# A change to a kernel

A Trainium2 kernel in raw Bass. Each change is traced through the code before it is run; then its result is given, and at the end why.

## The inputs

From the reference program:

~~~python
D_MODEL = 1024
BATCH = 1
SEQ = 512
DEPTH = 1
GMLP_WIDTH = 512
GMLP_GROUPS = 4
GMLP_GROUP_DIM = GMLP_WIDTH // GMLP_GROUPS
CHUNK = 128
ATTN_PATTERNS = ((128, 1), (512, 4), (2048, 16))
N_ATTN_GROUPS = len(ATTN_PATTERNS)
HEADS_PER_GROUP = 4
HEAD_DIM = 128
ATTN_GROUP_WIDTH = HEADS_PER_GROUP * HEAD_DIM
ATTN_WIDTH = N_ATTN_GROUPS * ATTN_GROUP_WIDTH
ROPE_DIM = HEAD_DIM // 4
ROPE_THETA = 500000.0
N_BRANCHES = 2
D_FF = 4 * D_MODEL
D_IN = 2 * GMLP_WIDTH + 3 * ATTN_WIDTH + N_BRANCHES * D_MODEL
NORM_EPS = 1e-6
MASK_VALUE = -1e30
DEPTH_2 = 2
CHUNK_2 = 64
N_MIXERS = 4
N_A = len(range(0, DEPTH_2, N_MIXERS))
N_B = len(range(1, DEPTH_2, N_MIXERS))
N_C = len(range(2, DEPTH_2, N_MIXERS))
N_D = len(range(3, DEPTH_2, N_MIXERS))
EPS = 1e-6
Q_BLOCK = 128
MLA_HEADS = 16
MLA_NOPE = 64
MLA_ROPE = 32
MLA_QK = MLA_NOPE + MLA_ROPE
MLA_V = 64
MLA_Q_RANK = 384
MLA_KV_RANK = 256
ROPE_BASE = 10000.0
ML_HEADS = 4
ML_QK = D_MODEL // 8
ML_V = D_MODEL // 4
def setup_inputs(seed=0):
    out = dict(first_inputs(seed))
    for name, value in second_inputs(seed + 1).items():
        if name != "x":
            out[name + "_2"] = value
    return out
def setup_inputs(seed=0):
    import zlib
    import numpy as np
    out = dict(_drawn_inputs(seed))
    spreads = {}
    factors = {'b_gate': 8.0,
     'ln_v_bias': 4.227,
     'norm_mix_2': 4.472,
     'norm_ffn_2': 3.105,
     'mla_q_norm_2': 8.0,
     'mla_kv_norm_2': 8.0,
     'mla_q_gain_2': 8.0,
     'mla_k_gain_2': 8.0,
     'mlstm_head_norm_2': 8.0}
    for name, (base, spread) in spreads.items():
        noise = np.random.default_rng([zlib.crc32(name.encode()), seed]).standard_normal(out[name].shape)
        drawn = base * np.exp(spread * noise) if base else spread * noise
        out[name] = __import__('jax').numpy.asarray(drawn.astype(out[name].dtype))
    for name, factor in factors.items():
        out[name] = (out[name] * factor).astype(out[name].dtype)
    return out
~~~

## The kernel

This version passes the check below. Parts that the changes do not touch are left out, as marked.

~~~python
from contextlib import ExitStack
import concourse.bass as bass
from concourse import mybir
P = 128
S = 512
D = 1024
NT = S // P
KD = D // P
UC = 2048
GW = 512
NG = 3
NH = 4
# ... lines 13 to 18 left out
LH, LQK, LV = 4, 128, 256
# ... lines 20 to 31 left out
MUL, ADD, SUB, MAXOP, BYP = ALU.mult, ALU.add, ALU.subtract, ALU.max, ALU.bypass
class Count:
    def __init__(self, handle):
        self.sem, self.base = handle, 0
    def at(self, n):
        return self.base + n
    def passed(self, n):
        self.base += n
# ... lines 40 to 49 left out
def mm3(pe, out, ah, al, bh, bl, start, stop):
    pe.matmul(out, ah, bh, start=start, stop=False)
    pe.matmul(out, ah, bl, start=False, stop=False)
    return pe.matmul(out, al, bh, start=False, stop=stop)
def plan_units(A):
# ... lines 55 to 65 left out
    at = {}
# ... lines 67 to 91 left out
        at[name] = len(units)
# ... lines 93 to 95 left out
        at[name] = len(units)
# ... lines 97 to 118 left out
    hq, hv = LH * LQK, LH * LV
    for h in range(LH):
# ... lines 121 to 129 left out
def build(nc, A, out, stop_after=99):
    with ExitStack() as ctx:
        def sb(name, shape, dt=F32):
            return ctx.enter_context(nc.sbuf_tensor(name, shape, dt))
        def count(name):
            return Count(ctx.enter_context(nc.semaphore(name)))
        units, at = plan_units(A)
# ... lines 137 to 143 left out
        RAW = sb("raw_weights", [P, 2, UC])
        WH = sb("weights_hi", [P, 2, UC], F32R)
        WL = sb("weights_lo", [P, 2, UC], F32R)
        NTH = sb("norm_T_hi", [P, KD, S], F32R)
        NTL = sb("norm_T_lo", [P, KD, S], F32R)
        AH = sb("act_T_hi", [P, 8, S], F32R)
        AL = sb("act_T_lo", [P, 8, S], F32R)
        X = sb("residual", [P, NT, D])
        IDENT = sb("ident", [P, P])
        MASK = sb("masks", [P, NG, MW], BF16)
        CM = sb("chunk_masks", [P, 2, S])
        COLS = sb("gain_columns", [P, 10, KD])
# ... lines 156 to 163 stand in the diff
        NACOL = SM[:, 416:432].rearrange("p (t h) -> p t h", t=NT)
        PS = ctx.enter_context(nc.psum_tensor("psum", [P, 8, 512], F32))
        (C_PRE, C_MLP, C_N0, C_F0, C_N1, C_F1, C_HEAD, C_GATE) = range(8)
        C_MISC, NCOL = 9, 9 * KD + QR // P + KVR // P
        def col(which, k):
            return COLS[:, which, k:k + 1]
# ... lines 170 to 175 left out
        stage_ld = count("stage_params_landed")
        c_cast = count("masks_cast")
# ... lines 178 to 182 left out
        tp = count("transposed")
        th = count("T_hi_made")
        tl = count("T_lo_made")
        ev = count("psum_evacuated")
        v1 = count("vector_step")
# ... lines 188 to 205 left out
        a1 = count("act_step")
        bcd = count("rows_broadcast")
        norm_counts = (sq, smk, xn, a1, ms, rt, rs, tp, th, tl)
# ... lines 209 to 217 left out
        def split_hi(act, u):
# ... lines 219 to 222 left out
            act.activation(WH[:, u % 2, 0:c], RAW[:, u % 2, 0:c], ACT.Copy).then_inc(w_hi, 1)
        def split_lo(dve, u):
            dve.wait_ge(w_hi, u + 1)
            c = units[u].cols
            dve.tensor_tensor(WL[:, u % 2, 0:c], RAW[:, u % 2, 0:c],
                              WH[:, u % 2, 0:c].bitcast(F32), SUB).then_inc(w_lo, 1)
# ... lines 229 to 233 left out
        def group_T(pe, u, off, step, kt, bank, srch, srcl, k0=0, width=S, ready=None):
            for k in range(kt):
                if ready:
                    ready(pe, k)
                w = slice(off + k * step, off + k * step + P)
                mm = mm3(pe, PS[:, bank, 0:width], WH[:, u % 2, w], WL[:, u % 2, w],
                         srch[:, k0 + k, :], srcl[:, k0 + k, :], k == 0, k == kt - 1)
            return mm.then_inc(gemm, 1)
        def group_N(pe, u, off, step, n, kt, out_ap, t, srch, srcl, k0=0, ready=None):
            for k in range(kt):
                if ready:
                    ready(pe, k)
                w = slice(off + k * step, off + k * step + n)
                tt = slice(t * P, t * P + P)
                mm = mm3(pe, out_ap, srch[:, k0 + k, tt], srcl[:, k0 + k, tt],
                         WH[:, u % 2, w], WL[:, u % 2, w], k == 0, k == kt - 1)
            return mm.then_inc(gemm, 1)
        def init_stage():
            rows = SCR[:, 4096:4096 + P]
            with nc.Block() as block:
                @block.sync
                def _(sp):
# ... lines 256 to 258 left out
                    sp.wait_ge(stage_ld.sem, 10 * 16)
                    load_unit(sp, 1)
                    sp.dma_start(MRAW, A["c_masks"]).then_inc(c_cast.sem, 16)
                    sp.dma_start(CM[:, :, :], A["c_cm"]).then_inc(c_cast.sem, 16)
                    sp.wait_ge(param.sem, 2 * 16)
                @block.scalar
                def _(act):
                    for row, v in ((8 * C_PRE, A["norm_mix_pre"][0]), (8 * C_MLP, A["norm_mlp_pre"][0]),
# ... lines 267 to 271 left out
                        act.dma_start(rows[row:row + n, :], v.rearrange("(k p) -> k p", p=P)).then_inc(stage_ld.sem, 16)
                    split_hi(act, 0)
                @block.tensor
                def _(pe):
                    pe.wait_ge(stage_ld.sem, 10 * 16)
                    pe.wait_ge(param.sem, 2 * 16)
                    pe.transpose(PS[:, 0, 0:NCOL], rows[0:NCOL, :], IDENT[0:NCOL, 0:NCOL]).then_inc(tp.sem, 1)
                @block.vector
                def _(dve):
                    split_lo(dve, 0)
                    dve.wait_ge(tp.sem, 1)
                    dve.tensor_copy(COLS[:, :, :].rearrange("p a k -> p (a k)")[:, 0:NCOL], PS[:, 0, 0:NCOL]).then_inc(v1.sem, 1)
            param.passed(32)
            stage_ld.passed(10 * 16)
            v1.passed(1); tp.passed(1)
        def norm_steps(which, bank0):
            XN = SCR[:, 0:NT * D].rearrange("p (t d) -> p t d", t=NT)
            ssum, mean, root, rstd = (SM[:, i * NT:i * NT + NT] for i in range(4))
            sq, smk, xn, a1, ms, rt, rs, tp, th, tl = (c.copy() for c in norm_counts)
            for c, n in zip(norm_counts, (2, 2, 2, 2, 1, 1, 1, KD, KD, KD)):
                c.passed(n)
            def bank(k):
                return PS[:, (bank0 + k) % 8, :]
            def norm_act(act):
# ... lines 296 to 301 left out
                for t in (1, 3):
                    act.activation(XN[:, t, :], X[:, t, :], ACT.Copy, scale=rstd[:, t:t + 1]).then_inc(a1.sem, 1)
                for k in range(KD):
                    act.wait_ge(tp.sem, tp.at(k + 1))
                    act.activation(NTH[:, k, :], bank(k), ACT.Copy,
                                   scale=col(which, k)).then_inc(th.sem, 1)
            def norm_dve(dve):
                for t in (2, 3):
                    dve.tensor_tensor_reduce(XN[:, t, :], X[:, t, :], X[:, t, :], 1.0, 0.0, MUL, ADD,
# ... lines 311 to 313 left out
                dve.tensor_scalar(mean, ssum, 1.0 / D, EPS, MUL, ADD).then_inc(ms.sem, 1)
# ... lines 315 to 319 left out
                for k in range(KD):
                    dve.wait_ge(th.sem, th.at(k + 1))
                    dve.scalar_tensor_tensor(NTL[:, k, :], bank(k), col(which, k),
                                             NTH[:, k, :].bitcast(F32), MUL, SUB).then_inc(tl.sem, 1)
            def norm_pe(pe):
                for t in range(NT):
                    if t % 2 == 0:
                        pe.wait_ge(xn.sem, xn.at(t // 2 + 1))
                    else:
                        pe.wait_ge(a1.sem, a1.at(t // 2 + 1))
                    for k in range(KD):
                        mm = pe.transpose(bank(k)[:, t * P:t * P + P], XN[:, t, k * P:k * P + P], IDENT[:, :])
                        if t == NT - 1:
                            mm.then_inc(tp.sem, 1)
# ... lines 334 to 336 left out
        def gmlp():
# ... lines 338 to 350 left out
            with nc.Block() as block:
                @block.sync
                def _(sp):
                    sp.dma_start(LG, A["ln_v_gain"][0:1, :].to_broadcast([P, GW])).then_inc(stage_ld.sem, 16)
                    sp.dma_start(LB, A["ln_v_bias"][0:1, :].to_broadcast([P, GW])).then_inc(stage_ld.sem, 16)
                    sp.dma_start(WS, A["w_spatial"][0].rearrange("g t s -> t g s")).then_inc(stage_ld.sem, 16)
                    sp.dma_start(BS, A["b_spatial"].to_broadcast([P, 4, P])).then_inc(stage_ld.sem, 16)
# ... lines 358 to 360 left out
                def _(pe):
                    norm_pe(pe)
                    for j in range(2):
                        u = u0 + j
                        pe.wait_ge(w_lo, u + 1)
                        for t in range(NT):
                            group_N(pe, u, 0, 256, 256, KD, PS[:, 4 + t, 256 * j:256 * j + 256], t, NTH, NTL,
                                    ready=ready if j == t == 0 else None)
                    for j in range(2):
                        pe.wait_ge(w_lo, u0 + 2 + j + 1)
                        for c in range(2):
                            group_T(pe, u0 + 2 + j, c * P, 256, KD, 2 * j + c, NTH, NTL)
                    pe.wait_ge(stage_ld.sem, stage_ld.at(64))
                    pe.wait_ge(ev.sem, ev.at(4))
                    for g in range(4):
                        mm = pe.transpose(PS[:, 4, g * P:g * P + P], WS[:, g, :], IDENT[:, :])
                    mm.then_inc(tp.sem, 1)
                    pe.wait_ge(v1.sem, v1.at(6))
                    for g in range(4):
# ... lines 380 to 382 left out
                        mm.then_inc(tp.sem, 1)
                @block.scalar
                def _(act):
# ... lines 386 to 388 left out
                    for t in range(NT):
                        act.wait_ge(gemm, g0 + 4 + t + 1)
                        act.activation(VG[:, t, :], PS[:, 4 + t, :], ACT.Gelu_apprx_tanh).then_inc(ev.sem, 1)
                    split_hi(act, u0 + 3)
                    for g in range(4):
# ... lines 394 to 397 left out
                        act.activation(UT[:, g, :], PS[:, g, :], ACT.Gelu_apprx_tanh).then_inc(ev.sem, 1)
                    split_hi(act, u0 + 4)
                    for g in range(4):
                        act.wait_ge(xn.sem, xn.at(g + 1))
                        act.activation(AH[:, g, :], TMP[:, g, :], ACT.Copy).then_inc(th.sem, 1)
                @block.vector
                def _(dve):
# ... lines 405 to 407 left out
                    for t in range(NT):
                        dve.wait_ge(ev.sem, ev.at(t + 1))
# ... lines 410 to 415 left out
                    dve.tensor_scalar(ve, mv[:, :, 1], EPS, None, ADD).then_inc(v1.sem, 1)
                    split_lo(dve, u0 + 3)
                    dve.wait_ge(c_cast.sem, c_cast.at(32))
# ... lines 419 to 422 left out
                    for t in range(NT):
                        mm = dve.tensor_scalar(VG[:, t, :], VG[:, t, :], mv[:, t, 0:1], rstd[:, t:t + 1], SUB, MUL)
                    mm.then_inc(v1.sem, 1)
                    dve.wait_ge(v1.sem, v1.at(4))
                    dve.wait_ge(stage_ld.sem, stage_ld.at(64))
                    dve.tensor_tensor(VG, VG, LG.unsqueeze(1).to_broadcast([P, NT, GW]), MUL).then_inc(v1.sem, 1)
                    dve.wait_ge(tp.sem, tp.at(1))
# ... lines 430 to 432 left out
                    dve.tensor_tensor(VG, VG, LB.unsqueeze(1).to_broadcast([P, NT, GW]), ADD).then_inc(v1.sem, 1)
                    split_lo(dve, u0 + 4)
                    for g in range(4):
                        dve.wait_ge(tp.sem, tp.at(g + 2))
                        dve.wait_ge(ev.sem, ev.at(4 + g + 1))
                        v = PS[:, (5, 6, 7, 4)[g], :].rearrange("p (c t) -> p c t", c=NT)
                        dve.tensor_tensor(TMP[:, g, :].rearrange("p (c t) -> p c t", c=NT), v,
                                          BS[:, g, :].unsqueeze(1).to_broadcast([P, NT, P]), ADD).then_inc(a1.sem, 1)
                        dve.wait_ge(a1.sem, a1.at(g + 1))
                        dve.tensor_tensor(TMP[:, g, :], TMP[:, g, :], UT[:, g, :], MUL).then_inc(xn.sem, 1)
                    for g in range(4):
                        dve.wait_ge(th.sem, th.at(g + 1))
                        dve.tensor_tensor(AL[:, g, :], TMP[:, g, :], AH[:, g, :].bitcast(F32), SUB).then_inc(tl.sem, 1)
            smk.passed(1); c_cast.passed(32)
            stage_ld.passed(64); ev.passed(8); tp.passed(5); v1.passed(6); rt.passed(1)
            ms.passed(4); xn.passed(4); th.passed(4); tl.passed(4); bcd.passed(1); a1.passed(4)
        def dilated():
# ... lines 450 to 471 left out
            with nc.Block() as block:
                @block.sync
                def _(sp):
                    sp.dma_start(COS, A["c_cos1"]).then_inc(stage_ld.sem, 16)
                    sp.dma_start(SIN, A["c_sin1"]).then_inc(stage_ld.sem, 16)
# ... lines 477 to 479 left out
                def _(pe):
                    def fill(h, f):
# ... lines 482 to 485 left out
                        if n >= 2:
                            pe.wait_ge(ev.sem, ev.at(n - 1))
# ... lines 488 to 518 left out
                    def values(h, t):
                        i, js = NT * h + t, tiles(t)
                        if t == 0:
                            pe.wait_ge(ev.sem, ev.at(NFILL * (h + 1)))
# ... lines 523 to 539 left out
                    for h in range(NH):
                        more = h + 1 < NH
                        for t in range(NT):
# ... lines 543 to 545 left out
                            else:
                                pe.wait_ge(w_lo, ug + t // 2 + 1)
                                pe.wait_ge(ev.sem, ev.at(NFILL * NH + t - 1))
# ... lines 549 to 559 left out
                def _(act):
                    def evac(h, f):
# ... lines 562 to 566 left out
                        if f < 6:
                            act.activation(QK[:, h % 2, f // 2, f % 2, :], bank, ACT.Copy).then_inc(ev.sem, 1)
                        elif f < 8:
                            act.activation(VN[:, h % 2, 2 * (f - 6):2 * (f - 6) + 2, 0:256],
                                           bank.rearrange("p (t e) -> p t e", t=2), ACT.Copy).then_inc(ev.sem, 1)
                        else:
                            act.activation(VN[:, h % 2, :, 256:384], bank.rearrange("p (t e) -> p t e", t=NT),
                                           ACT.Copy).then_inc(ev.sem, 1)
                    def store(h):
                        act.wait_ge(otd.sem, otd.at(h + 1))
                        act.activation(AH[:, 4 + h, :], PS[:, 6, :], ACT.Copy).then_inc(th.sem, 1)
                    for f in range(NFILL):
                        evac(0, f)
                    for h in range(NH):
                        more = h + 1 < NH
                        for t in range(NT):
# ... lines 583 to 590 left out
                            for b in (0, 2):
                                act.wait_ge(ptr.sem, ptr.at(3 * i + b + 1))
                                w = min(512, m - 512 * b)
                                act.activation(PT[:, 512 * b:512 * b + w], PS[:, 2 + b, 0:w], ACT.Copy).then_inc(pte.sem, 1)
# ... lines 595 to 597 left out
                            else:
# ... lines 599 to 601 left out
                                act.activation(GATE[:, t, :], PS[:, (NFILL * NH + t) % 2, :], ACT.Copy).then_inc(ev.sem, 1)
                    store(NH - 1)
                @block.vector
                def _(dve):
                    def behind(h, f):
# ... lines 607 to 613 left out
                        dve.wait_ge(ev.sem, ev.at(NFILL * h + f + 1))
# ... lines 615 to 619 left out
                        dve.tensor_tensor(z, z, R1, ADD).then_inc(ropes.sem, 1)
                        dve.wait_ge(ropes.sem, ropes.at(r + 1))
                    def store(h):
                        dve.wait_ge(th.sem, th.at(h + 1))
                        dve.tensor_tensor(AL[:, 4 + h, :], PS[:, 6, :], AH[:, 4 + h, :].bitcast(F32), SUB).then_inc(tl.sem, 1)
                    dve.wait_ge(stage_ld.sem, stage_ld.at(32))
                    for f in range(NFILL):
                        behind(0, f)
                    for h in range(NH):
                        more = h + 1 < NH
                        for t in range(NT):
# ... lines 631 to 633 left out
                            for g in range(NG):
# ... lines 635 to 637 left out
                                dve.tensor_tensor_reduce(SB[:, o:o + w], PS[:, 2 + g, 0:w], MASK[:, g, m0:m0 + w],
                                                         1.0, -3.0e38, ADD, MAXOP, mx[:, g:g + 1]).then_inc(smk.sem, 1)
                                o += w
                            dve.wait_ge(smk.sem, smk.at(NG * (i + 1)))
                            dve.tensor_reduce(mall, mx, AX.X, MAXOP).then_inc(a1.sem, 1)
                            dve.wait_ge(a1.sem, a1.at(i + 1))
# ... lines 644 to 665 left out
        def gates():
# ... lines 667 to 669 left out
            with nc.Block() as block:
# ... lines 671 to 675 left out
                def _(pe):
                    n = 4
                    for j in range(2):
                        for q in range(0 if j else 2, 4):
                            u = u0 + 6 * j + q
                            pe.wait_ge(w_lo, u + 1)
                            for c in range(2):
                                if n >= 8:
                                    pe.wait_ge(ev.sem, ev.at(n - 8 + 1 if n - 8 < 8 else 8))
                                group_T(pe, u, c * P, 256, KD, n % 8, NTH, NTL)
                                n += 1
                        for b in range(2):
                            u = u0 + 6 * j + 4 + b
                            pe.wait_ge(w_lo, u + 1)
                            for c in range(4):
                                pe.wait_ge(ev.sem, ev.at(8 * j + 4 * b + c + 1))
# ... lines 692 to 813 left out
        def ffn(which, name, up, down, gain, last=False):
# ... lines 815 to 824 left out
            with nc.Block() as block:
# ... lines 826 to 874 left out
                def hi(act, i, d):
# ... lines 876 to 878 left out
                    act.activation(WH[:, u % 2, :], RAW[:, u % 2, :], ACT.Copy).then_inc(w_hi, 1)
                @block.scalar
                def _(act):
                    norm_act(act)
                    with act.Fori(0, NF) as i:
                        for d in range(2):
                            hi(act, i, d)
                            for f in (2 * d, 2 * d + 1):
# ... lines 887 to 891 left out
                                act.activation(AH[:, f, :], HS[:, f, :], ACT.Copy).then_inc(fh.sem, 1)
                        for d in range(2, 4):
                            hi(act, i, d)
                def lo(dve, i, d):
                    u = u0 + d + 1
                    dve.wait_ge(w_hi, i * 4 + (u + 1))
                    dve.tensor_tensor(WL[:, u % 2, :], RAW[:, u % 2, :], WH[:, u % 2, :].bitcast(F32),
                                      SUB).then_inc(w_lo, 1)
                @block.vector
                def _(dve):
# ... lines 902 to 905 left out
                    with dve.Fori(0, NF) as i:
                        for d in range(2):
                            lo(dve, i, d)
                            for f in (2 * d, 2 * d + 1):
                                dve.wait_ge(fh.sem, i * 4 + fh.at(f + 1))
                                dve.tensor_tensor(AL[:, f, :], HS[:, f, :], AH[:, f, :].bitcast(F32), SUB).then_inc(fl.sem, 1)
                        for d in range(2):
                            lo(dve, i, 2 + d)
                            for t in range(NT):
                                dve.wait_ge(gemm, i * per_step + (gb + 4 + 4 * d + t + 1))
                                z = ACC[:, t, 512 * d:512 * d + 512]
                                dve.tensor_tensor(z, PS[:, t, :], z, ADD).then_inc(acc_s.sem, 1)
# ... lines 918 to 925 left out
            with nc.Block() as block:
# ... lines 927 to 933 left out
                def _(dve):
                    dve.wait_ge(stage_ld.sem, stage_ld.at(16))
# ... lines 936 to 938 left out
                    dve.tensor_scalar(mean, ssum, 1.0 / D, EPS, MUL, ADD).then_inc(ms.sem, 1)
# ... lines 940 to 943 left out
                    for t in range(NT):
                        dve.scalar_tensor_tensor(X[:, t, :], TMP[:, t, :], rstd[:, t:t + 1], X[:, t, :], MUL, ADD).then_inc(resid.sem, 1)
            resid.passed(NT); stage_ld.passed(16); sq.passed(NT)
            ms.passed(1); rt.passed(1); rs.passed(1); v1.passed(NT)
        def mla_down():
# ... lines 949 to 956 left out
            with nc.Block() as block:
                loads(block, u0, u0 + 3)
                @block.tensor
                def _(pe):
# ... lines 961 to 970 left out
                    for k in range(5):
# ... lines 972 to 978 left out
                        mm.then_inc(tp.sem, 1)
                @block.scalar
                def _(act):
# ... lines 982 to 997 left out
                    for k in range(5):
                        act.wait_ge(tp.sem, tp.at(k + 1))
                        act.activation(AH[:, k, :], PS[:, k, :], ACT.Copy, scale=col(C_MISC, k)).then_inc(th.sem, 1)
                @block.vector
                def _(dve):
# ... lines 1003 to 1006 left out
                    dve.tensor_scalar(mean[:, 0:4], ssum[:, 0:4], 1.0 / QR, EPS, MUL, ADD).then_inc(ms.sem, 1)
# ... lines 1008 to 1015 left out
                    dve.tensor_scalar(mean[:, 4:8], ssum[:, 4:8], 1.0 / KVR, EPS, MUL, ADD).then_inc(ms.sem, 1)
# ... lines 1017 to 1021 left out
                    for k in range(5):
                        dve.wait_ge(th.sem, th.at(k + 1))
                        dve.scalar_tensor_tensor(AL[:, k, :], PS[:, k, :], col(C_MISC, k),
                                                 AH[:, k, :].bitcast(F32), MUL, SUB).then_inc(tl.sem, 1)
            sq.passed(8); ms.passed(2); rt.passed(2); rs.passed(2); xn.passed(12)
            tp.passed(5); th.passed(5); tl.passed(5)
        def mla():
# ... lines 1029 to 1073 left out
            order = fills[0] + fills[1] + heads01
# ... lines 1075 to 1081 left out
            for job in order:
# ... lines 1083 to 1089 left out
            with nc.Block() as block:
                @block.sync
                def _(sp):
                    sp.dma_start(ROPE, A["c_rope2"]).then_inc(stage_ld.sem, 16)
                    for j, name in enumerate(("mla_q_gain_2", "mla_k_gain_2")):
                        sp.dma_start(G[:, j, :], A[name][0:1, MNOPE:MQK].to_broadcast([P, MROPE])).then_inc(stage_ld.sem, 16)
# ... lines 1096 to 1101 left out
                def _(pe):
                    def job(what):
                        m = idx[what]
                        if m >= 2:
                            pe.wait_ge(ev.sem, ev.at(emptied[m - 2]))
                            if order[m - 2][0] == "out":
                                pe.wait_ge(tl.sem, tl.at(order[m - 2][1] + 1))
# ... lines 1109 to 1117 left out
                        elif kind == "tr":
# ... lines 1119 to 1122 left out
                            mm.then_inc(tp.sem, 1)
                        else:
# ... lines 1125 to 1127 left out
                            mm.then_inc(tp.sem, 1)
                    def scores(n):
                        pe.wait_ge(ev.sem, ev.at(emptied[idx[("tr", 1, n)]]))
# ... lines 1131 to 1137 left out
                    def turn(n):
                        pe.wait_ge(pex.sem, pex.at(4 * n + 4))
                        for c in range(3):
                            q = 3 * n + c
                            if c == 0 and n:
                                pe.wait_ge(a1.sem, a1.at(n))
# ... lines 1144 to 1150 left out
                    def values(n):
                        pe.wait_ge(pte.sem, pte.at(2 * n + 2))
                        pe.wait_ge(a1.sem, a1.at(n + 1))
# ... lines 1154 to 1177 left out
                def _(act):
                    def empty(what):
                        m = idx[what]
                        src = PS[:, bank(m), :]
                        if what[0] == "q":
                            g, t = what[1:]
                            act.wait_ge(gemm, gb + 8 * g + t + 1)
                            act.activation(QK[:, g % 2, 0, t, :, :].rearrange("p h e -> p (h e)"), src[:, 0:384], ACT.Copy).then_inc(ev.sem, 1)
                        elif what[0] == "kv":
# ... lines 1187 to 1189 left out
                            act.activation(QK[:, g % 2, 1, t, :, 0:MNOPE], kv[:, :, 0:MNOPE], ACT.Copy).then_inc(ev.sem, 1)
                            act.activation(VN[:, g % 2, t, :, :], kv[:, :, MNOPE:MNOPE + MV], ACT.Copy).then_inc(ev.sem, 1)
                        elif what[0] == "tr":
                            j, h = what[1:]
                            act.wait_ge(tp.sem, tp.at(turned[m]))
                            act.activation((QT, KT)[j][:, h % 2, :], src[0:MQK, :], ACT.Copy, scale=GC[:, j:j + 1]).then_inc(ev.sem, 1)
                        else:
                            act.wait_ge(tp.sem, tp.at(turned[m]))
                            act.activation(NTH[:, what[1], :], src, ACT.Copy).then_inc(ev.sem, 1)
                    def squares(g, j):
# ... lines 1200 to 1204 left out
                        act.wait_ge(ev.sem, ev.at(emptied[idx[("kv" if j else "q", g, NT - 1)]]))
# ... lines 1206 to 1238 left out
                    for n in range(MH):
# ... lines 1240 to 1243 left out
                        for k in (0, 2):
# ... lines 1245 to 1248 left out
                            act.activation(PT[:, 4 * k * P:w * P], PS[:, 3 + (3 * n + k) % 2, 0:(w - 4 * k) * P], ACT.Copy).then_inc(pte.sem, 1)
# ... lines 1250 to 1264 left out
                def _(dve):
                    def shared_rope(g):
                        if g >= 2:
                            dve.wait_ge(tp.sem, tp.at(turned[idx[("tr", 1, 4 * g - 5)]]))
                        dve.tensor_copy(QK[:, g % 2, 1, :, :, MNOPE:MQK], KR.unsqueeze(2).to_broadcast([P, NT, 4, MROPE])).then_inc(xn.sem, 1)
                    def sums(g, j):
                        dve.wait_ge(sq.sem, sq.at(2 * g + j + 1))
                        dve.tensor_reduce(ssum[:, 16 * j:16 * j + 16], SQ.rearrange("p (r e) -> p r e", e=MQK), AX.X, ADD).then_inc(ms.sem, 1)
                    def means(g):
                        dve.wait_ge(ms.sem, ms.at(3 * g + 2))
                        dve.tensor_scalar(mean, ssum, 1.0 / MQK, EPS, MUL, ADD).then_inc(ms.sem, 1)
# ... lines 1276 to 1281 left out
                    def rotate(g):
# ... lines 1283 to 1289 left out
                        for j in range(2):
                            x1, x2 = QK[:, g % 2, j, :, :, 64:80], QK[:, g % 2, j, :, :, 80:96]
                            dve.tensor_tensor(x1, RT[:, 4 * j], RT[:, 4 * j + 1], SUB).then_inc(ropes.sem, 1)
                            dve.tensor_tensor(x2, RT[:, 4 * j + 2], RT[:, 4 * j + 3], ADD).then_inc(ropes.sem, 1)
                    def mask(n):
                        if n:
                            dve.wait_ge(ptr.sem, ptr.at(3 * n))
                        for t in S_AT:
# ... lines 1298 to 1300 left out
                            dve.tensor_tensor_reduce(SB[:, off[t]:off[t] + w], PS[:, b, c:c + w], CM[:, 0, S - w:S], 1.0, -3.0e38,
                                                     ADD, MAXOP, mx[:, t:t + 1]).then_inc(smk.sem, 1)
# ... lines 1303 to 1311 left out
                    def out_lo(pair):
                        m = idx[("out", pair)]
                        dve.wait_ge(ev.sem, ev.at(emptied[m]))
                        dve.tensor_tensor(NTL[:, pair, :], PS[:, bank(m), :], NTH[:, pair, :].bitcast(F32), SUB).then_inc(tl.sem, 1)
# ... lines 1316 to 1319 left out
                    dve.wait_ge(stage_ld.sem, stage_ld.at(48))
# ... lines 1321 to 1334 left out
                    for n in range(MH):
# ... lines 1336 to 1339 left out
                        dve.tensor_copy(PT[:, 4 * P:8 * P], PS[:, 3 + (3 * n + 1) % 2, :]).then_inc(a1.sem, 1)
# ... lines 1341 to 1358 left out
            stage_ld.passed(48); tl.passed(8); ropes.passed(16); tp.passed(turned[-1]); ev.passed(emptied[-1])
            for s in (smk, sc, pex):
                s.passed(4 * MH)
            ptr.passed(3 * MH); pte.passed(2 * MH)
            for s in (a1, ond, pvd, smx, rcp):
                s.passed(MH)
            xn.passed(4); sq.passed(8); ms.passed(12); rt.passed(4); rs.passed(4); v1.passed(9); fs.passed(4); fr.passed(32)
        def mlstm():
            u0 = at["mlstm"]
            gb = groups_total[u0 - 1]
            NTRI = NT * (NT + 1) // 2
            HS = SCR[:, 0:4096].rearrange("p (t e) -> p t e", t=NT)
            OG = SCR[:, 4096:8192].rearrange("p (t e) -> p t e", t=NT)
            QK = SCR[:, 8192:10240].rearrange("p (b j s) -> p b j s", b=2, j=2)
            VN = SCR[:, 10240:12288].rearrange("p (b t e) -> p b t e", b=2, t=NT)
            ZB = SCR[:, 12288:13568]
# ... lines 1375 to 1381 stand in the diff
            S_AT = {3: (2, 0), 2: (3, 0), 0: (3, 3 * P), 1: (4, 0)}
            order = [("f", 0, f) for f in range(6)]
            for h in range(LH):
                order += [("f", h + 1, f) for f in range(2) if h + 1 < LH]
                order += [("out", 2 * h - 2 + i) for i in range(2) if h]
                order += [("f", h + 1, f) for f in range(2, 6) if h + 1 < LH]
            order += [("out", 2 * LH - 2 + i) for i in range(2)]
            idx = {job: m for m, job in enumerate(order)}
            def groups_behind(h, f):
                return gb + 10 * h + (2, 4, 5, 6, 8, 10)[f]
            norm_act, norm_dve, norm_pe, ready = norm_steps(C_N1, 0)
            with nc.Block() as block:
                @block.sync
# ... lines 1395 to 1401 stand in the diff
                @block.tensor
                def _(pe):
                    norm_pe(pe)
                    def job(what):
                        m = idx[what]
                        bank = m % 2
                        if m >= 2:
                            pe.wait_ge(ev.sem, ev.at(m - 1))
                            if order[m - 2][0] == "out":
                                pe.wait_ge(tl.sem, tl.at(order[m - 2][1] + 1))
                        if what[0] == "f":
# ... lines 1413 to 1415 left out
                            if f // 2 == 1:
                                group_T(pe, u, (f % 2) * KD * P, P, KD, bank, NTH, NTL)
                            else:
                                for i in range(2):
                                    group_N(pe, u, 0, LV, LV, KD, PS[:, bank, i * LV:i * LV + LV], 2 * (f % 2) + i, NTH, NTL,
# ... lines 1421 to 1427 left out
                    def scores(h):
                        pe.wait_ge(ev.sem, ev.at(idx[("f", h, 3)] + 1))
# ... lines 1430 to 1447 left out
                    def values(h):
# ... lines 1449 to 1451 left out
                            pe.wait_ge(ond.sem, ond.at(h))
                        for t in range(NT):
                            for j in range(t + 1):
                                mm = pe.matmul(PS[:, 6 + t // 2, (t % 2) * LV:(t % 2) * LV + LV],
                                               PT[:, off[t] + j * P:off[t] + j * P + P], VN[:, h % 2, j, :],
                                               start=j == 0, stop=j == t)
# ... lines 1458 to 1468 stand in the diff
                    for t in range(NT):
                        for c, r in ((0, RNA), (4, RNM)):
                            mm = pe.transpose(PS[:, 6, 8 * t + c:8 * t + c + 4], r[:, t * P:t * P + P], IDENT[0:LH, 0:LH])
                    mm.then_inc(tp.sem, 1)
                    for f in range(3, 6):
                        job(("f", 0, f))
                    pe.wait_ge(v1.sem, v1.at(11))
                    for h in range(LH):
                        more = h + 1 < LH
# ... lines 1478 to 1492 left out
                    for i in range(2):
                        job(("out", 2 * LH - 2 + i))
                @block.scalar
                def _(act):
                    norm_act(act)
                    def empty(what):
                        m = idx[what]
                        bank = PS[:, m % 2, :]
                        if what[0] == "f":
# ... lines 1502 to 1505 left out
                            two = slice(2 * (f % 2), 2 * (f % 2) + 2)
                            pair = bank.rearrange("p (t e) -> p t e", t=2)
                            if f < 2:
                                act.activation(VN[:, h % 2, two, :], pair, ACT.Copy).then_inc(ev.sem, 1)
                            elif f < 4:
                                act.activation(QK[:, h % 2, f - 2, :], bank, ACT.Copy, scale=(1.0, float(LQK) ** -0.5)[f - 2]).then_inc(ev.sem, 1)
                            else:
                                act.activation(OG[:, two, LV * h:LV * h + LV], pair, ACT.Sigmoid).then_inc(ev.sem, 1)
                        else:
                            k = what[1]
# ... lines 1516 to 1522 stand in the diff
                        act.activation(row, row, ACT.Tanh, scale=1.0 / CAP).then_inc(a1.sem, 1)
                    act.wait_ge(a1.sem, a1.at(3))
                    act.activation(LF, LF, ACT.Exp, scale=-CAP).then_inc(a1.sem, 1)
                    act.wait_ge(a1.sem, a1.at(4))
                    act.activation(LF, LF, ACT.Ln, bias=1.0).then_inc(a1.sem, 1)
# ... lines 1528 to 1534 stand in the diff
                    for h in range(LH):
                        more = h + 1 < LH
                        for i, t in enumerate(S_AT):
                            w = (t + 1) * P
                            act.wait_ge(smx.sem, smx.at(4 * h + i + 1))
# ... lines 1540 to 1544 left out
                        for c in (0, 2):
# ... lines 1546 to 1549 left out
                            act.activation(PT[:, 4 * c * P:w * P], PS[:, 2 + c, 0:(w - 4 * c) * P], ACT.Copy).then_inc(pte.sem, 1)
# ... lines 1551 to 1561 left out
                                           accum_out=ssum[:, t:t + 1]).then_inc(sq.sem, 1)
                        act.wait_ge(ms.sem, ms.at(h + 1))
                        act.activation(root, mean, ACT.Sqrt).then_inc(rt.sem, 1)
                        if more:
                            empty(("f", h + 1, 5))
                    for i in range(2):
# ... lines 1568 to 1573 stand in the diff
                    def out_lo(k):
                        m = idx[("out", k)]
                        dve.wait_ge(ev.sem, ev.at(m + 1))
                        dve.scalar_tensor_tensor(AL[:, k, :], PS[:, m % 2, :], col(C_HEAD, k), AH[:, k, :].bitcast(F32),
# ... lines 1578 to 1592 stand in the diff
                    dve.wait_ge(v1.sem, v1.at(6))
                    dve.tensor_tensor_scan(RNM, RA, RA, 0.0, MAXOP, MAXOP).then_inc(v1.sem, 1)
                    dve.wait_ge(v1.sem, v1.at(7))
                    dve.tensor_scalar(RNA, RNM, -1.0, None, MUL).then_inc(v1.sem, 1)
                    dve.wait_ge(v1.sem, v1.at(8))
                    dve.tensor_tensor(RNM, NB, RNA, ADD).then_inc(v1.sem, 1)
                    dve.tensor_copy(AROW[:, :], RA).then_inc(v1.sem, 1)
                    lo(0, 2)
                    dve.wait_ge(a1.sem, a1.at(6))
                    dve.tensor_copy(NACOL, PS[:, 6, 0:32].rearrange("p (t n) -> p t n", t=NT)[:, :, 0:4]).then_inc(v1.sem, 1)
                    lo(0, 4)
                    for h in range(LH):
                        more = h + 1 < LH
# ... lines 1606 to 1608 left out
                        for t in S_AT:
                            w = (t + 1) * P
                            dve.tensor_tensor(ZB[:, off[t]:off[t] + w], PS[:, 5, 0:w], CM[:, 1, S - w:S], ADD).then_inc(smx.sem, 1)
                        if more:
                            lo(h + 1, 0)
                        for i, t in enumerate(S_AT):
# ... lines 1615 to 1619 left out
                            dve.tensor_tensor_reduce(z, PS[:, b, c:c + w], z, 1.0, 0.0, MUL, ADD, den[:, t:t + 1]).then_inc(smk.sem, 1)
# ... lines 1621 to 1637 left out
                        e = slice(LV * h, LV * h + LV)
# ... lines 1639 to 1643 left out
                        dve.tensor_scalar(mean, ssum, 1.0 / LV, EPS, MUL, ADD).then_inc(ms.sem, 1)
# ... lines 1645 to 1647 left out
                        for t in range(NT):
                            dve.scalar_tensor_tensor(HS[:, t, e], HS[:, t, e], rstd[:, t:t + 1], OG[:, t, e],
                                                     MUL, MUL).then_inc(xn.sem, 1)
                    for i in range(2):
                        out_lo(2 * LH - 2 + i)
            for s in (smk, sc, pex, smx, sq, xn):
# ... lines 1654 to 1660 stand in the diff
                @block.sync
                def _(sp):
                    sp.dma_start(out[0].rearrange("(t p) d -> p t d", p=P), X[:, :, :]).then_inc(stored.sem, 16)
                    sp.wait_ge(stored.sem, stored.at(16))
                    sp.wait_ge(w_ld[0], 16)
                    sp.wait_ge(w_ld[1], 16)
# ... lines 1667 to 1687 left out
def constants():
# ... lines 1689 to 1707 left out
        return (np.arange(S, dtype=np.float32)[:, None] * inv[None, :]).astype(np.float64)
# ... lines 1709 to 1714 left out
    sel = np.zeros((LH, LH, P), np.float32)
    for h in range(LH):
# ... lines 1717 to 1719 left out
_INS = ["x", "norm_mix_pre", "w_in", "b_gate", "ln_v_gain", "ln_v_bias", "w_spatial", "b_spatial",
# ... lines 1721 to 1723 left out
        "mlstm_w_in_2", "mlstm_w_if_2", "mlstm_b_if_2", "mlstm_head_norm_2", "mlstm_w_o_2",
# ... lines 1725 to 1740 left out
    for i, (shape, dtype) in enumerate(_OUTS):
# ... lines 1742 to 1747 left out
~~~

## The check

Each version is built for the chip and then run in the instruction-level simulator with its race detector on. The run must end, and the outputs must be finite and agree with the reference within bounds. A version can fail by a data race, a semaphore race, a deadlock, NaN or inf, wrong values, a read of memory that it has not written, or a refusal by the build. The simulator fills memory that was never written with NaN and refuses most reads of bytes that still belong to an earlier tile.

## Change 1, to the kernel above

~~~diff
--- before.py
+++ after.py
@@ -156,8 +156,8 @@
         SCR = sb("scratch", [P, 16384])
         MRAW = SCR[:, 10240:10240 + NG * MW]
         SM = sb("small", [P, 512])
-        WFH = sb("gate_weights_hi", [P, 64], F32R)
-        WFL = sb("gate_weights_lo", [P, 64], F32R)
+        WFH = sb("gate_weights_hi", [P, KD, 36], F32R)
+        WFL = sb("gate_weights_lo", [P, KD, 36], F32R)
         SEL = SCR[0:LH, 15360:15872].rearrange("p (h n) -> p h n", h=LH)
         AROW = SCR[0:LH, 15872:16384]
         EM = SM[:, 400:416].rearrange("p (t h) -> p t h", t=NT)
@@ -1375,7 +1375,7 @@
             PT = SCR[:, 13568:14848]
             JUNK = SCR[:, 14848:15104]
             WR = SCR[:, 4096:4160].rearrange("p (k n) -> p k n", k=KD)
-            BI = SCR[0:LH, 4160:4162]
+            BI = (SCR[0:LH, 4160:4161], SCR[32:32 + LH, 4160:4161])
             GI, LF, NB, RA, RNA, RNM, ONE = (SCR[0:LH, 512 + 512 * i:1024 + 512 * i] for i in range(7))
             den, dab, dmx, rden, ssum, mean, root, rstd = (SM[:, 200 + 4 * i:204 + 4 * i] for i in range(8))
             off = [t * (t + 1) // 2 * P for t in range(NT)]
@@ -1395,7 +1395,7 @@
                 def _(sp):
                     sp.dma_start(WR, A["mlstm_w_if_2"][0].rearrange("(k p) n -> p k n", p=P)).then_inc(stage_ld.sem, 16)
                     for c in range(2):
-                        sp.dma_start(BI[:, c:c + 1], A["mlstm_b_if_2"][0:1, LH * c:LH * c + LH].rearrange("o n -> n o")).then_inc(stage_ld.sem, 16)
+                        sp.dma_start(BI[c], A["mlstm_b_if_2"][0:1, LH * c:LH * c + LH].rearrange("o n -> n o")).then_inc(stage_ld.sem, 16)
                     sp.dma_start(SEL[:, :, :], A["c_sel"]).then_inc(stage_ld.sem, 16)
                     for u in range(u0, u0 + 12):
                         load_unit(sp, u + 2)
@@ -1458,11 +1458,9 @@
                         mm.then_inc(pvd.sem, 1)
                     job(("f", 0, 0))
                     pe.wait_ge(v1.sem, v1.at(1))
-                    for c in range(2):
-                        for k in range(KD):
-                            w = slice(8 * k + 4 * c, 8 * k + 4 * c + 4)
-                            mm = mm3(pe, PS[0:LH, 2 + c, :], WFH[:, w], WFL[:, w], NTH[:, k, :], NTL[:, k, :], k == 0, k == KD - 1)
-                        mm.then_inc(tp.sem, 1)
+                    for k in range(KD):
+                        mm = mm3(pe, PS[0:36, 2, :], WFH[:, k, :], WFL[:, k, :], NTH[:, k, :], NTL[:, k, :], k == 0, k == KD - 1)
+                    mm.then_inc(tp.sem, 1)
                     job(("f", 0, 1))
                     job(("f", 0, 2))
                     pe.wait_ge(v1.sem, v1.at(9))
@@ -1516,7 +1514,10 @@
                             act.wait_ge(otd.sem, otd.at(k + 1))
                             act.activation(AH[:, k, :], bank, ACT.Copy, scale=col(C_HEAD, k)).then_inc(ev.sem, 1)
                     act.wait_ge(stage_ld.sem, stage_ld.at(64))
-                    act.activation(WFH[:, :], SCR[:, 4096:4160], ACT.Copy).then_inc(a1.sem, 1)
+                    act.wait_ge(c_cast.sem, c_cast.at(1))
+                    for c in range(2):
+                        mm = act.activation(WFH[:, :, 32 * c:32 * c + LH], WR[:, :, LH * c:LH * c + LH], ACT.Copy)
+                    mm.then_inc(a1.sem, 1)
                     empty(("f", 0, 0))
                     for c, row in enumerate((GI, LF)):
                         act.wait_ge(v1.sem, v1.at(2 + c))
@@ -1528,7 +1529,7 @@
                     empty(("f", 0, 1))
                     empty(("f", 0, 2))
                     empty(("f", 0, 3))
-                    act.wait_ge(tp.sem, tp.at(3))
+                    act.wait_ge(tp.sem, tp.at(2))
                     act.activation(EM, PS[:, 6, 0:32].rearrange("p (t n) -> p t n", t=NT)[:, :, 4:8], ACT.Exp).then_inc(a1.sem, 1)
                     empty(("f", 0, 4))
                     empty(("f", 0, 5))
@@ -1568,6 +1569,8 @@
                         empty(("out", 2 * LH - 2 + i))
                 @block.vector
                 def _(dve):
+                    dve.memset(WFH[:, :, :].bitcast(F32), 0.0)
+                    dve.memset(WFL[:, :, :].bitcast(F32), 0.0).then_inc(c_cast.sem, 1)
                     norm_dve(dve)
                     def lo(h, f):
                         split_lo(dve, u0 + 3 * h + f // 2 + 1)
@@ -1578,15 +1581,19 @@
                                                  MUL, SUB).then_inc(tl.sem, 1)
                     dve.memset(ONE, 1.0).then_inc(c_cast.sem, 1)
                     dve.wait_ge(a1.sem, a1.at(1))
-                    dve.tensor_tensor(WFL[:, :], SCR[:, 4096:4160], WFH[:, :].bitcast(F32), SUB).then_inc(v1.sem, 1)
+                    for c in range(2):
+                        mm = dve.tensor_tensor(WFL[:, :, 32 * c:32 * c + LH], WR[:, :, LH * c:LH * c + LH],
+                                               WFH[:, :, 32 * c:32 * c + LH].bitcast(F32), SUB)
+                    mm.then_inc(v1.sem, 1)
                     lo(0, 0)
                     for c, row in enumerate((GI, LF)):
-                        dve.wait_ge(tp.sem, tp.at(c + 1))
-                        dve.tensor_scalar(row, PS[0:LH, 2 + c, :], BI[:, c:c + 1], None, ADD).then_inc(v1.sem, 1)
+                        if c == 0:
+                            dve.wait_ge(tp.sem, tp.at(1))
+                        dve.tensor_scalar(row, PS[32 * c:32 * c + LH, 2, :], BI[c], None, ADD).then_inc(v1.sem, 1)
                     dve.wait_ge(a1.sem, a1.at(2))
                     dve.tensor_scalar(GI, GI, CAP, None, MUL).then_inc(v1.sem, 1)
                     dve.wait_ge(a1.sem, a1.at(5))
-                    dve.wait_ge(c_cast.sem, c_cast.at(1))
+                    dve.wait_ge(c_cast.sem, c_cast.at(2))
                     dve.tensor_tensor_scan(NB, ONE, LF, 0.0, MUL, ADD).then_inc(v1.sem, 1)
                     dve.wait_ge(v1.sem, v1.at(5))
                     dve.tensor_tensor(RA, GI, NB, ADD).then_inc(v1.sem, 1)
@@ -1654,7 +1661,7 @@
                 s.passed(4 * LH)
             for s in (ond, pvd, rcp, bcd, ms, rt, rs, fr):
                 s.passed(LH)
-            stage_ld.passed(64); a1.passed(6); v1.passed(11); c_cast.passed(1); tp.passed(3); ev.passed(len(order))
+            stage_ld.passed(64); a1.passed(6); v1.passed(11); c_cast.passed(2); tp.passed(2); ev.passed(len(order))
             otd.passed(2 * LH); tl.passed(2 * LH); ptr.passed(3 * LH); pte.passed(2 * LH); fs.passed(2 * LH)
         def store_now():
             with nc.Block() as block:
~~~

### Trace

1. Hunks in order.
 - Allocation: `WFH`, `WFL` grow from [P, 64] to [P, KD, 36], F32R.
 - `BI` becomes two [4, 1] views, `SCR[0:4, 4160:4161]` and `SCR[32:36, 4160:4161]`.
 - Sync: two bias DMAs target `BI[c]`; `stage_ld` still gets four increments of 16.
 - PE: two eight-trip chains into banks 2 and 3 become one chain into `PS[0:36, 2, :]`, with one `tp` increment instead of two.
 - ACT: new wait on `c_cast.at(1)`, two copies into column blocks of `WFH`, one `a1` increment.
 - ACT: the EM wait goes from `tp.at(3)` to `tp.at(2)`.
 - DVE: two memsets at the head of the block, the second incrementing `c_cast`.
 - DVE: `WFL` made in two blocks; bias adds read bank 2 at partitions 0 and 32; the wait for `ONE` becomes `c_cast.at(2)`.
 - Tail: `c_cast.passed(2)`, `tp.passed(2)`.

2. Space. Per partition each buffer goes from 256 to 8·36·4 = 1152 bytes, together 1792 bytes more. The printed tensors give eight of 16384 (131072), `SCR` 65536, `IDENT` 512, `CM` 4096, `COLS` 320, `SM` 2048, and the new pair 2304: 205888 in all. `MASK` adds 6·MW and MW is in a left-out line, as may be other tensors. Against about 208 KiB, about 6,900 bytes remain before `MASK`. The total cannot be formed, and no printed line shows an overflow.

3. Column layout. `WR` is [P, 8, 8]. For c = 0, `WR[:, :, 0:4]` goes to columns 0:4; for c = 1, `WR[:, :, 4:8]` goes to 32:36. Shapes are [128, 8, 4] on both sides. A stationary column is an output partition, so input gates land on partitions 0–3 and forget gates on 32–35. The readers use `PS[32 * c:32 * c + LH, 2, :]`: c = 0 feeds GI, c = 1 feeds LF. Bias c takes `mlstm_b_if_2` entries 4c to 4c+3, as before. The pairing is right.

4. Do columns 4–31 hold garbage? PE reads `WFH[:, k, :]` whole. Both memsets cover all 36 columns of every k, with F32 zeros through a bitcast of the same bytes. Columns 4–31 then produce zero on PSUM partitions 4–31, which nobody reads. No unwritten byte reaches the matmul.

5. Memset against the ACT copy, both writing `WFH`. The first memset has no increment; the second carries `c_cast`. ACT has `act.wait_ge(c_cast.sem, c_cast.at(1))`. Does the second's completion cover the first? The Trainium skill gives the VectorE queue as strict FIFO. Neither memset depends on the other. The warning that the drain does not protect a read after a write does not apply to them, since they touch different buffers. ACT's overwrite is therefore ordered.

6. Memset against the later DVE write of `WFL`. DVE waits `a1.at(1)`, which ACT raises only after `c_cast.at(1)`. The `WFL` memset has completed by then. The norm's two `a1` increments were passed by `norm_steps`, so `a1.at(1)` is the new one. Closed.

7. Visibility to PE. The last `WFL` subtraction raises v1 to 1. It followed a1, which the second ACT copy raises after the first on ACT's FIFO. `pe.wait_ge(v1.sem, v1.at(1))` therefore stands behind the memsets, both copies and both subtractions. The subtractions write disjoint columns, so neither needs the other's result.

8. `c_cast` values. At block start the base has been passed 32 by `gmlp`. DVE raises base+1 (`WFL` memset), then base+2 (`ONE` memset after the norm). ACT wants base+1, which can only be the first since both come from one queue in order. The scan wants base+2, so it needs `ONE`. The tail passes 2. Could ACT's wait hang? The memsets precede every DVE wait in this block. No cycle.

9. `tp` values. After the norm's KD are passed, the chain's last `mm` raises 1, and the RNA/RNM transposes raise 2. DVE waits `tp.at(1)` once; its second read of bank 2 follows on the same engine and needs the same finished chain. ACT's EM wait is now `tp.at(2)`, the transposes. `NACOL` waits on `a1.at(6)`, behind EM. Tail 2. Left-out lines could hold another `tp` wait; none is visible.

10. The accumulation chain. k = 0 opens with `start=True`, the other 23 products accumulate, and k = 7 ends with `stop`. M = 36 covers two quadrants, and the start clears both in bank 2. Between start and stop no other group writes bank 2: jobs use banks 0 and 1. Output is 512 fp32, one bank. Partitions 36–63 are neither written nor read.

11. Bank 2 conflicts. The norm's bank 2 was last read by DVE's `NTL` pass, before v1 = 1, and by ACT's `NTH` pass, before a1 = 1. PE starts after both. DVE's reads end before v1 = 3; scores of head 0 reuse bank 2 only after `pe.wait_ge(v1.sem, v1.at(11))`. ACT empties banks 0 and 1 meanwhile. No collision.

12. Operand legality of the second bias add. Input is PSUM at partition 32, pointer scalar is SBUF at 32, output is SBUF at 0. There is only one SBUF input, so the Trainium skill's two-SBUF-input hang condition is not met. An input's start quadrant differing from that of the last instruction that read the same memory only leads to holding in that model. The aligned start of 32 explains the 36-column layout.

13. `BI[1]` bytes. SCR[32:36, 4160] lies after `WR` (4096:4160) and outside the norm's `XN` (0:4096). It shares bytes with `OG` (4096:8192), first written by `empty(("f", 0, 4))`. ACT gets there after `tp.at(2)`, whose transposes follow PE's `v1.at(9)`; both bias reads are done at v1 = 3. The DMA is covered by ACT's `stage_ld.at(64)` and then a1 = 1 for DVE. Closed.

14. F32R operands. The memsets write `WFH` and `WFL` as plain F32, while the other printed writers store into F32R views. Could the build demand that every writer of an F32R matmul operand round to that dtype? The Trainium skill does not say. Zero needs no rounding, so the values are exact. The question stays open as a build risk, with no line showing a refusal.

15. v1 counts: 1 for `WFL`, 2 and 3 for the gates, then unchanged up to 11. ACT's `v1.at(2 + c)` matches the two bias adds.

16. Weighing. Every ordering traced is held by a printed wait, and the counts agree with the tail. The riskiest new access is ACT's partial write of `WFH` over the memset, closed by `act.wait_ge(c_cast.sem, c_cast.at(1))`. The remaining doubts are the builder's view of F32 writes into F32R storage and the unseen space total. The forecast is a pass.

Verdict before the run: it passes the check (chance of passing: 73 in 100).

### Result

The version passed the check. It also gave the right result on a Trainium2 chip.

## Why change 1 passed

A near version failed with a data race:

~~~text
RaceCondition: Single-core race (core 0)
WRITE(scratch) without proper synchronization with prior op WRITE(scratch) which is DVE instruction #1010, but this WRITE is only synchronized with DVE instructions through #1007.
Prior Instruction I-10231 : DVE Memset out=[dt.float32@scratch_set+3584:[[16384, 4], [1, 512]]] mode=Const constant=1065353216  update:S[masks_cast]++1
[cut]
~~~

From that version to this one:

~~~diff
--- before.py
+++ after.py
@@ -1515,5 +1515,5 @@
                             act.activation(AH[:, k, :], bank, ACT.Copy, scale=col(C_HEAD, k)).then_inc(ev.sem, 1)
                     act.wait_ge(stage_ld.sem, stage_ld.at(64))
-                    act.wait_ge(c_cast.sem, c_cast.at(2))
+                    act.wait_ge(c_cast.sem, c_cast.at(1))
                     for c in range(2):
                         mm = act.activation(WFH[:, :, 32 * c:32 * c + LH], WR[:, :, LH * c:LH * c + LH], ACT.Copy)
@@ -1572,5 +1572,4 @@
                     dve.memset(WFH[:, :, :].bitcast(F32), 0.0)
                     dve.memset(WFL[:, :, :].bitcast(F32), 0.0).then_inc(c_cast.sem, 1)
-                    dve.memset(ONE, 1.0).then_inc(c_cast.sem, 1)
                     norm_dve(dve)
                     def lo(h, f):
@@ -1581,4 +1580,5 @@
                         dve.scalar_tensor_tensor(AL[:, k, :], PS[:, m % 2, :], col(C_HEAD, k), AH[:, k, :].bitcast(F32),
                                                  MUL, SUB).then_inc(tl.sem, 1)
+                    dve.memset(ONE, 1.0).then_inc(c_cast.sem, 1)
                     dve.wait_ge(a1.sem, a1.at(1))
                     for c in range(2):
~~~

`ONE` could break most easily. It is `SCR[0:LH, 3584:4096]`, and the norm's `XN` is `SCR[:, 0:4096]`, so `ONE` shares bytes with `XN[:, 3, :]` (3072 to 4095). In this version `dve.memset(ONE, 1.0)` stands after `norm_dve(dve)`. That routine's last loop waits `th.at(k + 1)` to k = 7. ACT raises `th` only after `tp`, which PE raises on its t = 3 transposes, so `XN` is dead by then.

The near version set `ONE` before `norm_dve(dve)`. The message names that memset, at `scratch_set+3584`, as the prior write. The later write is not named. It is likely DVE's own `tensor_tensor_reduce` into `XN[:, 3, :]`, since ACT's scaled write of those bytes should come behind later DVE steps. Besides the race, the norm would overwrite the ones before the scan reads them (not run).

The two memsets that stay at the head touch only `WFH` and `WFL`, which the norm does not use. ACT's copies wait for them with `act.wait_ge(c_cast.sem, c_cast.at(1))`. The rule comes from the message and the code's offsets: two writes of the same scratch bytes need synchronization. The version passed on the chip too.

The trace in hindsight. The forecast was right. Steps 4 to 7 decided it: the zeros, the two column blocks and PE's read are ordered by `c_cast.at(1)`, `a1.at(1)` and `v1.at(1)`. The trace did not test `ONE` against `XN`: step 8 counts its increment, and step 13 compares `XN` only with the bias bytes. The placement after `norm_dve(dve)` was therefore left unexamined. The result settles the doubt of step 14 about F32 zeros in F32R storage and the unformed total of step 2: the build accepted both. Steps 2 and 9 rested in part on left-out lines and said so.

To carry over. When memsets are moved to the head of a block and share a semaphore count, compare each one's byte range with every alias of that scratch used later in the block. Buffers of their own can be set early; a view over the norm's workspace must wait until the norm has finished with it.
